# A change to a kernel

A Trainium2 kernel in Tile. Each change is traced through the code before it is run; then its result is given, and at the end why.

## The inputs

From the reference program:

~~~python
D_MODEL = 1024
BATCH = 1
SEQ = 1024
DEPTH = 1
CTX_LEN = 256
GRID_W = 64
MLA_HEADS = 8
NOPE_DIM = 64
ROPE_DIM = 32
V_DIM = 64
QK_DIM = NOPE_DIM + ROPE_DIM
Q_LORA = 256
KV_LORA = 128
MLA_WIDTH = MLA_HEADS * V_DIM
F_GROUPS = 4
F_GROUP_DIM = 128
F_WIDTH = F_GROUPS * F_GROUP_DIM
D_MIX = MLA_WIDTH + F_WIDTH
IN_SPLITS = (Q_LORA, KV_LORA, ROPE_DIM, MLA_WIDTH, F_WIDTH, F_WIDTH)
D_IN = sum(IN_SPLITS)
ROPE_BASE = 10000.0
Q_BLOCK = 128
LN_EPS = 1e-6
DEEPNORM_ALPHA = (2.0 * DEPTH) ** 0.25
DEEPNORM_BETA = (8.0 * DEPTH) ** -0.25
kernel_name = "hybrid_mla_fnet_prefix_block"
_drawn_inputs = setup_inputs
def setup_inputs(seed: int = 0) -> dict:
    key = jax.random.key(seed)
    ks = jax.random.split(key, 20)
    f32 = jnp.float32
    nrm = lambda k, shape, s: jax.random.normal(k, shape, f32) * s
    return {
        "x": nrm(ks[0], (BATCH, SEQ, D_MODEL), 1.0),
        "c": nrm(ks[1], (BATCH, D_MODEL), 1.0),
        "ctx": nrm(ks[2], (BATCH, CTX_LEN, D_MODEL), 1.0),
        "c_ctx": nrm(ks[3], (D_MODEL,), 1.0),
        "w_ada": nrm(ks[4], (DEPTH, D_MODEL, 3 * D_MODEL), 0.5 * D_MODEL ** -0.5),
        "b_ada": nrm(ks[5], (DEPTH, 3 * D_MODEL), 0.02),
        "w_in": nrm(ks[6], (DEPTH, D_MODEL, D_IN), D_MODEL ** -0.5),
        "b_in": nrm(ks[7], (DEPTH, D_IN), 0.02),
        "q_norm_g": 1.0 + nrm(ks[8], (DEPTH, Q_LORA), 0.02),
        "w_q_up": nrm(ks[9], (DEPTH, Q_LORA, MLA_HEADS * QK_DIM), Q_LORA ** -0.5),
        "kv_norm_g": 1.0 + nrm(ks[10], (DEPTH, KV_LORA), 0.02),
        "w_kv_up": nrm(ks[11], (DEPTH, KV_LORA, MLA_HEADS * (NOPE_DIM + V_DIM)), KV_LORA ** -0.5),
        "w_fourier": nrm(ks[12], (DEPTH, F_WIDTH, F_WIDTH), F_WIDTH ** -0.5),
        "b_fourier": nrm(ks[13], (DEPTH, F_WIDTH), 0.02),
        "w_out": nrm(ks[14], (DEPTH, D_MIX, D_MODEL), DEEPNORM_BETA * D_MIX ** -0.5),
        "b_out": nrm(ks[15], (DEPTH, D_MODEL), 0.02),
        "post_ln_g": 1.0 + nrm(ks[16], (DEPTH, D_MODEL), 0.02),
        "post_ln_b": nrm(ks[17], (DEPTH, D_MODEL), 0.02),
    }
def setup_inputs(seed=0):
    import zlib
    import numpy as np
    out = dict(_drawn_inputs(seed))
    spreads = {}
    factors = {'ctx': 8.0,
     'c_ctx': 8.0,
     'b_ada': 8.0,
     'b_in': 8.0,
     'q_norm_g': 8.0,
     'w_q_up': 8.0,
     'kv_norm_g': 8.0,
     'w_kv_up': 3.114,
     'b_fourier': 64.0,
     'b_out': 22.193,
     'post_ln_g': 7.963,
     'post_ln_b': 8.226}
    for name, (base, spread) in spreads.items():
        noise = np.random.default_rng([zlib.crc32(name.encode()), seed]).standard_normal(out[name].shape)
        drawn = base * np.exp(spread * noise) if base else spread * noise
        out[name] = __import__('jax').numpy.asarray(drawn.astype(out[name].dtype))
    for name, factor in factors.items():
        out[name] = (out[name] * factor).astype(out[name].dtype)
    return out
~~~

## The kernel

This version passes the check below. Parts that the changes do not touch are left out, as marked.

~~~python
import math
from contextlib import ExitStack
import numpy as np
import concourse.bass as bass
import concourse.tile as tile
from concourse import mybir
from concourse.masks import make_identity
from concourse._compat import with_exitstack
F32 = mybir.dt.float32
F32R = mybir.dt.float32r
F16 = mybir.dt.float16
BF16 = mybir.dt.bfloat16
# ... lines 13 to 17 left out
PSUM = bass.MemoryType.PSUM
P = 128
D = 1024
T = 1024
TC = 256
HEADS = 8
QK = 96
# ... lines 25 to 33 left out
SEQ = "h0' s S0b f ga S0a P0 S1a P1 S1c S0c m0 l0' gv S1b c0 x1' h1' t0 Ra m1 Rv x0 c1 t1 l1' f ga gv".split()
PVL = eval('[[0,1,2,3,4],[5,6,7,8,9]]')
TABP = eval('(("to", 0),)')
HI_CUTS = (((0, 1280, 'a'),), ((0, 1280, 'a'),))
LO_CUTS = (((0, 1280, 'p'),), ((0, 1280, 'p'),))
RBE = 'p'
GME = 'p'
LAST = {30: "oe h0' S0b S0a P0 S1a P1 S1c S0c m0 l0' S1b c0 x1' T1a' T1b' t0 U1a' T1c' Ra m1 Rv x0 c1 t1 U1b' U1c'".split(),
        31: "x1' E T0a' T0b' P0 U0a' T0c' P1 U0b' U0c' Ra Rv s T1a' T1b' U1a' E T1c' U1b' U1c' s r".split(),
# ... lines 43 to 55 stand in the diff
STEPS = {18: (("w", 0, 0), ("m", 4), ("m", 5)), 21: (("w", 1, 0), ("m", 6), ("m", 7)), 29: (("w", 0, 1),)}
# ... lines 57 to 63 stand in the diff
BP = False
BQ = {"0": False, "1": True, "v": "v"}['0']
BV = False
BACC = {'dynamic_dma_scratch_size': int('1024')}
LIFT = 15.0 * math.log(2.0)
@with_exitstack
def tile_hybrid_block(ctx: ExitStack, tc: tile.TileContext, a, out, dbg=None):
    nc = tc.nc
    const = ctx.enter_context(tc.tile_pool(name="const", bufs=1))
    big = ctx.enter_context(tc.tile_pool(name="big", bufs=NU4))
    small = ctx.enter_context(tc.tile_pool(name="small", bufs=2))
    def u4(shape, dt, name):
        return big.tile(shape, dt, tag="u4", name=name)
# ... lines 77 to 87 stand in the diff
        rest.append((hi, lo, src))
    def lo_v():
        hi, lo, src = rest.pop()
        nc.vector.tensor_tensor(out=lo, in0=src, in1=hi.bitcast(F32), op=ALU.subtract)
    def value(hi):
        return hi.bitcast(F32) if hi.dtype == F32R else hi
    def split_ps(hi, lo, ps, scale=None):
        if scale is None:
            nc.scalar.activation(out=hi, in_=ps, func=AF.Copy)
            nc.vector.tensor_tensor(out=lo, in0=ps, in1=value(hi), op=ALU.subtract)
        else:
            nc.scalar.activation(out=hi, in_=ps, func=AF.Copy, scale=scale)
            nc.vector.scalar_tensor_tensor(out=lo, in0=ps, scalar=scale, in1=value(hi),
                                           op0=ALU.mult, op1=ALU.subtract)
    def rsqrt(y, v, n):
        hv = small.tile([P, n], F32, tag="rs_v", name="rs_v")
        t = small.tile([P, n], F32, tag="rs_t", name="rs_t")
        nc.scalar.activation(out=t, in_=v, func=AF.Sqrt, bias=eps)
        nc.vector.tensor_scalar(out=hv, in0=v, scalar1=EPS, scalar2=-0.5, op0=ALU.add, op1=ALU.mult)
        nc.vector.reciprocal(out=y, in_=t)
        if n == 1:
            nc.vector.scalar_tensor_tensor(out=t, in0=y, scalar=hv, in1=y, op0=ALU.mult, op1=ALU.mult)
        else:
            nc.vector.tensor_tensor(out=t, in0=y, in1=y, op=ALU.mult)
            nc.vector.tensor_tensor(out=t, in0=t, in1=hv, op=ALU.mult)
        nc.vector.scalar_tensor_tensor(out=y, in0=t, scalar=1.5, in1=y, op0=ALU.add, op1=ALU.mult)
    def ln_stats(mv, xt):
        st = small.tile([P, 2, 6], F32, tag="bn", name="bn")
        for i in range(2):
            nc.vector.bn_stats(out=st[:, i, :], in_=xt[:, i * 512:(i + 1) * 512])
        nc.vector.bn_aggr(out=mv, in_=st)
    def dump(name, ap):
        if dbg is not None and name in dbg:
            nc.sync.dma_start(out=dbg[name], in_=ap)
    def mm3(ps, pairs, start=True):
        n = len(pairs)
        for i, (sh, sl, mh, ml) in enumerate(pairs):
            nc.tensor.matmul(ps, lhsT=sh, rhs=mh, start=(start and i == 0), stop=False)
            nc.tensor.matmul(ps, lhsT=sh, rhs=ml, start=False, stop=False)
            nc.tensor.matmul(ps, lhsT=sl, rhs=mh, start=False, stop=(i == n - 1))
    cols = const.tile([P, 51], F32, name="cols")
    nc.sync.dma_start(out=cols, in_=a["cols"])
# ... lines 130 to 135 stand in the diff
    make_identity(nc, ident)
    sel4 = const.tile([P, 4], F32, name="sel4")
    nc.vector.tensor_tensor(out=sel4[:, 0:2], in0=ident[:, 0:2], in1=ident[:, 32:34], op=ALU.add)
    nc.vector.tensor_tensor(out=sel4[:, 2:4], in0=ident[:, 64:66], in1=ident[:, 96:98], op=ALU.add)
    tr_ctx, ps_ctx, start_ctx = ExitStack(), ExitStack(), ExitStack()
    pools["tr"] = tr_ctx.enter_context(tc.tile_pool(name="ps_tr", bufs=3, space=PSUM, reuse_waits="tile"))
    pools["mm"] = ps_ctx.enter_context(tc.tile_pool(name="ps_mm", bufs=5, space=PSUM, reuse_waits="tile"))
    init = start_ctx.enter_context(tc.tile_pool(name="init", bufs=int("18"), reuse_waits="tile"))
    sc32 = init.tile([P, 8, 32], F32, tag="sc32", name="sc32", bufs=1)
# ... lines 145 to 148 left out
    def mm(name):
        return pools["mm"].tile([P, 512], F32, tag="mm", name=name)
# ... lines 151 to 155 left out
    class WBlock:
# ... lines 157 to 161 left out
        def load_half(self, kh):
            raw = i4([P, 4, 256], f"wr{self.col}_{kh}") if self.late else u4([P, 4, 256], F32, f"wr{self.col}_{kh}")
            nc.sync.dma_start(out=raw, in_=w_in[:, 4 * kh:4 * kh + 4, self.col:self.col + 256])
            self.raw[kh] = raw
        def split(self, kh, act=False, k0=0, k1=4):
            if k0 == 0:
                self.parts = (u4([P, 4, 256], F32R, f"wh{self.col}_{kh}"),
                              u4([P, 4, 256], F32R, f"wl{self.col}_{kh}"))
            hi, lo = self.parts
            (split_ps if act else split)(hi[:, k0:k1], lo[:, k0:k1], self.raw[kh][:, k0:k1])
            for k in range(k0, k1):
                self.hi[4 * kh + k] = hi[:, k, :]
                self.lo[4 * kh + k] = lo[:, k, :]
    class WPack:
# ... lines 176 to 186 left out
        def split(self, kh, i, how=None, p0=0, p1=4):
            if p0 == 0:
                self.parts = (u4([P, 4, 256], F32R, f"wh{kh}{i}"), u4([P, 4, 256], F32R, f"wl{kh}{i}"))
            hi, lo = self.parts
            (how or split)(hi[:, p0:p1], lo[:, p0:p1], self.raw[kh, i][:, p0:p1])
            for p in range(p0, p1):
                k, b = divmod(4 * i + p, 3)
                self.blocks[b].hi[4 * kh + k] = hi[:, p, :]
                self.blocks[b].lo[4 * kh + k] = lo[:, p, :]
    mod = const.tile([P, 8, 4], F32, name="mod")
    w_mod = a["w_ada"].rearrange("(k p) (s c) -> p k s c", p=P, s=3)
    GROUPS = [(i,) for i in range(8)]
    ada, ada_ps, ada_rows = {}, {}, {}
    def load_group(g):
        n = P * len(GROUPS[g])
        kk = 512 // n
        c0 = P * GROUPS[g][0]
        for k0 in range(0, 8, kk):
            w = i4([P, kk, 2, n], f"wada{g}_{k0}")
            for j in range(2):
                nc.sync.dma_start(out=w[:, :, j], in_=w_mod[:, k0:k0 + kk, j, c0:c0 + n])
            for i in range(kk):
                ada[g, k0 + i] = w[:, i]
    def ada_mms(g):
        n = P * len(GROUPS[g])
        ps = ada_ps[g] = tr(f"ada{g}")
# ... lines 213 to 217 left out
        row = small.tile([P, 256], F32, tag="h", name="row", bufs=4)
        nc.scalar.activation(out=row[:, 0:n], in_=ps[:, 0:n], func=AF.Copy)
        ada_rows[g] = row
    def ada_out(g):
        row, pt, m = ada_rows[g], ada_ps[g][:, 256:264], len(GROUPS[g])
        for i in range(m):
            nc.tensor.matmul(pt[:, 4 * i:4 * i + 4], lhsT=row[:, i * P:(i + 1) * P], rhs=sel4, start=True, stop=True)
        pv = pt[:, 0:4 * m].rearrange("p (i j) -> p i j", j=4)
        d0 = GROUPS[g][0]
        dts = slice(d0, d0 + m)
        nc.vector.tensor_tensor(out=mod[:, dts, 0:2], in0=pv[:, :, 0:2],
                                in1=bada[:, d0:d0 + m].unsqueeze(2).to_broadcast([P, m, 2]), op=ALU.add)
        nc.vector.scalar_tensor_tensor(out=mod[:, dts, 2:4], in0=pv[:, :, 2:4], scalar=1.0,
                                       in1=bada[:, 8 + d0:8 + d0 + m].unsqueeze(2).to_broadcast([P, m, 2]),
                                       op0=ALU.add, op1=ALU.add)
    def norm_factors(tiles, which, mv=None):
        n = len(tiles)
        if mv is None:
            mv = small.tile([P, n, 2], F32, tag="mv", name=f"mv_{which}")
            for i, t in enumerate(tiles):
                ln_stats(mv[:, i, :], t)
        nm = small.tile([P, n], F32, tag="nm", name=f"nm_{which}")
        nc.vector.tensor_scalar_mul(nm, mv[:, :, 0], -1.0)
        rs = small.tile([P, n], F32, tag="rs", name=f"rs_{which}")
        rsqrt(rs, mv[:, :, 1], n)
        return nm, rs
    def layer_norm(tiles, which, engines=("v",)):
        layer_norm_apply(tiles, norm_factors(tiles, which), engines)
    def layer_norm_apply(tiles, factors, engines=("v",), cs=slice(0, D)):
        nm, rs = factors
        for i, t in enumerate(tiles):
            eng = {"v": nc.vector, "g": nc.gpsimd}[engines[i % len(engines)]]
            eng.tensor_scalar(out=t[:, cs], in0=t[:, cs], scalar1=nm[:, i:i + 1], scalar2=rs[:, i:i + 1],
                              op0=ALU.add, op1=ALU.mult)
    def modulate(tiles, dt, which, hi, lo):
        n = len(tiles) * P
        pt = tr(f"h{which}_{dt}")
# ... lines 255 to 265 left out
    def fm_mms(ps, w, m, half, ks, parts=range(3)):
# ... lines 267 to 273 left out
    def x_tr(half, dt, ts=range(4)):
        if ts[0] == 0:
            xps[half, dt] = tr(f"x{half}_{dt}")
        pt = xps[half, dt]
# ... lines 278 to 312 left out
        ps, hs, bias = fps[g, half], slice(512 * half, 512 * half + 512), bfm[:, 4 + g:5 + g]
# ... lines 314 to 328 left out
    dram = ctx.enter_context(tc.tile_pool(name="dram", bufs=1, space=bass.MemoryType.DRAM))
    gsum = dram.tile([2, 512], F32, name="gsum")
# ... lines 331 to 335 left out
        ps = tr(f"gate{cs[0]}")
# ... lines 337 to 454 left out
    for b in range(1, 4):
# ... lines 456 to 463 left out
        else:
            for k2 in range(4):
# ... lines 466 to 468 left out
                for k in range(2):
                    wt_hi.append(hi[:, k, :])
                    wt_lo.append(lo[:, k, :])
# ... lines 472 to 474 left out
    for t in range(2):
        ct = i4([P, D], f"ctx{t}")
        nc.sync.dma_start(out=ct, in_=a["ctx"][t * P:(t + 1) * P, :])
        c_t.append(ct)
    btm = i4([P, 416], "btm")
    nc.sync.dma_start(out=btm, in_=a["b_in"][:, 0:416].to_broadcast([P, 416]))
# ... lines 481 to 483 left out
    ssq = const.tile([P, 8], F32, name="ssq")
    ssk = const.tile([P, 10], F32, name="ssk")
    rq = const.tile([P, 8], F32, name="rq")
    rk = const.tile([P, 10], F32, name="rk")
    rcos = const.tile([P, 8, 32], F32, name="rcos")
    rsin = const.tile([P, 8, 32], F32, name="rsin")
    nc.sync.dma_start(out=rcos, in_=a["rcos"])
    nc.sync.dma_start(out=rsin, in_=a["rsin"])
    def rope(dst, src, cos, sin, n, eng):
        t2 = small.tile([P, n, 32], F32, tag=f"rope{n}", name="rope", bufs=2 if n == 2 else 3)
        eng.tensor_tensor(out=dst, in0=src, in1=cos, op=ALU.mult)
        for hf in range(2):
            o, s = slice(16 * hf, 16 * hf + 16), slice(16 - 16 * hf, 32 - 16 * hf)
            eng.tensor_tensor(out=t2[:, :, o], in0=src[:, :, s], in1=sin[:, :, o], op=ALU.mult)
        nc.gpsimd.tensor_tensor(out=dst, in0=dst, in1=t2, op=ALU.add)
# ... lines 499 to 502 left out
    def token_tile(t):
        ps = mm(f"tm{t}")
        if t < 8:
            sl = slice(t % 4 * P, (t % 4 + 1) * P)
            mm3(ps[:, 0:416], [(hT[k, t // 4][:, 0, sl], hT[k, t // 4][:, 1, sl], wt_hi[k], wt_lo[k]) for k in range(8)])
            nc.vector.tensor_tensor(out=pt_(t), in0=ps[:, 0:416], in1=btm, op=ALU.add)
        else:
            sl = slice((t - 8) * P, (t - 7) * P)
            mm3(ps[:, 0:256], [(hc_hi[k // 4][:, k % 4, sl], hc_lo[k // 4][:, k % 4, sl],
                                wt_hi[k][:, 160:416], wt_lo[k][:, 160:416]) for k in range(8)])
            nc.vector.tensor_tensor(out=pt_(t)[:, 160:416], in0=ps[:, 0:256], in1=btm[:, 160:416], op=ALU.add)
        sq = small.tile([P, 512], F32, tag="h", name="sq", bufs=4)
# ... lines 515 to 517 left out
    def normalise(t0, t1):
        ts = slice(t0, t1)
        if t0 < 8:
            nc.vector.tensor_scalar_mul(ssq[:, ts], ssq[:, ts], 1.0 / 256)
            rsqrt(rq[:, ts], ssq[:, ts], t1 - t0)
        nc.vector.tensor_scalar_mul(ssk[:, ts], ssk[:, ts], 1.0 / 128)
        rsqrt(rk[:, ts], ssk[:, ts], t1 - t0)
        for t in range(t0, t1):
# ... lines 526 to 528 left out
        for t in range(t0, t1, 2):
# ... lines 530 to 532 left out
            else:
                nc.gpsimd.tensor_scalar(out=dst, in0=src, scalar1=1.0, scalar2=0.0, op0=ALU.mult, op1=ALU.add)
    def latents_t(hf):
        cs = slice(512 * hf, 512 * hf + 512)
        for kt in range(2):
            pt = tr(f"qt{kt}{hf}")
            for i in range(4):
                nc.tensor.transpose(pt[:, i * P:(i + 1) * P], pt_(4 * hf + i)[:, kt * P:(kt + 1) * P], ident)
            split_ps(qT_hi[kt][:, cs], qT_lo[kt][:, cs], pt, scale=qg[:, kt:kt + 1])
        pt = tr(f"ckt{hf}")
        for i in range(4):
            nc.tensor.transpose(pt[:, i * P:(i + 1) * P], pt_(4 * hf + i)[:, 256:384], ident)
        split_ps(ck_hi[:, cs], ck_lo[:, cs], pt, scale=kg)
# ... lines 546 to 553 left out
    for kt in range(2):
        raw = u4([P, 768], F32, f"wqr{kt}")
        nc.sync.dma_start(out=raw, in_=a["w_q_up"][kt * P:(kt + 1) * P, :])
        hi = u4([P, 768], F32R, f"wqh{kt}")
        lo = u4([P, 768], F32R, f"wql{kt}")
        split(hi, lo, raw)
        wq.append((hi, lo))
# ... lines 561 to 573 left out
    dft = const.tile([P, P], F32, name="dft")
# ... lines 575 to 580 left out
    nc.gpsimd.memset(wnr, 0.0)
    for r in range(6):
        r0 = 32 * (r // 2) + 4 * (r % 2)
        nc.sync.dma_start(out=wnr[r0:r0 + 4, :], in_=a["wfn"])
    def map_weights():
        wp = u4([P, 2, 512], F32, "wp")
        wm = u4([P, 2, 512], F32, "wm")
        nc.gpsimd.tensor_tensor(out=wp, in0=wfa, in1=wfr, op=ALU.add)
# ... lines 589 to 596 stand in the diff
        wp_hi, wp_lo, wm_hi, wm_lo = map_weights()
    qps = {}
    def q_mms(t, hg):
        sl = slice(t * P, (t + 1) * P)
        ps = mm(f"qup{t}{hg}")
        cs = slice(384 * hg, 384 * hg + 384)
        mm3(ps[:, 0:384], [(qT_hi[k][:, sl], qT_lo[k][:, sl], wq[k][0][:, cs], wq[k][1][:, cs])
                           for k in range(2)])
        qps[t, hg] = ps
    def q_out(t, hg):
        ps = qps[t, hg]
        pv = ps[:, 0:384].rearrange("p (h d) -> p h d", d=QK)
        nc.scalar.activation(out=q_sb[hg][:, :, t, 0:64], in_=pv[:, :, 0:64], func=AF.Copy)
        rope(q_sb[hg][:, :, t, 64:96], pv[:, :, 64:96], rcos[:, t, :].unsqueeze(1).to_broadcast([P, 4, 32]),
             rsin[:, t, :].unsqueeze(1).to_broadcast([P, 4, 32]), 4, nc.vector)
    with tc.manual_schedule(engines={ET.PE}):
# ... lines 613 to 617 left out
        pt = tr("cktc")
        for i in range(2):
            nc.tensor.transpose(pt[:, i * P:(i + 1) * P], pt_(8 + i)[:, 256:384], ident)
        split_ps(ckc[:, 0, :], ckc[:, 1, :], pt[:, 0:256], scale=kg)
        start_ctx.close()
        mid_ctx = ExitStack()
        pools["e"] = mid_ctx.enter_context(tc.tile_pool(name="epool", bufs=2, reuse_waits="tile"))
        qpool = mid_ctx.enter_context(tc.tile_pool(name="qpool", bufs=2, reuse_waits="tile"))
        q_sb = [qpool.tile([P, 4, 8, QK], F32, tag="q", name=f"q_sb{i}") for i in range(2)]
        def tables(nm, NK):
            tabs = []
            for ty in range(2):
# ... lines 630 to 632 left out
                for hf in range(2):
                    split(hi[:, 2 * hf:2 * hf + 2], lo[:, 2 * hf:2 * hf + 2], raw[:, 2 * hf:2 * hf + 2], nc.gpsimd if (nm, ty) in TABP else None)
                tabs.append([(hi[:, nt], lo[:, nt]) for nt in range(4)])
# ... lines 636 to 644 left out
    if WP == 2:
        wp_hi, wp_lo, wm_hi, wm_lo = map_weights()
    if WP == 1:
        wp_hi, wp_lo, wm_hi, wm_lo = map_weights()
# ... lines 649 to 653 left out
    split(wk[:, 0, :], wk[:, 1, :], wkr[:, 0, :])
# ... lines 655 to 659 left out
    def on_act(f):
        late["a"].append(f) if late["on"] else f()
    def on_dve(f):
        late["v"].append(f) if late["on"] else f()
    def evac(hi, lo, ps, pool, scale=None):
        if not pool:
            sc = 1.0 if scale is None else scale
            on_act(lambda: nc.scalar.activation(out=hi, in_=ps, func=AF.Copy, scale=sc))
            if scale is None:
                on_dve(lambda: nc.vector.tensor_tensor(out=lo, in0=ps, in1=value(hi), op=ALU.subtract))
            else:
                on_dve(lambda: nc.vector.scalar_tensor_tensor(out=lo, in0=ps, scalar=sc, in1=value(hi),
                                                              op0=ALU.mult, op1=ALU.subtract))
# ... lines 673 to 676 left out
        t = small.tile([P, 512], F32, tag="h", name="sp", bufs=4)
# ... lines 678 to 681 left out
        nc.gpsimd.tensor_scalar(out=hi, in0=tv, scalar1=1.0, scalar2=0.0, op0=ALU.mult, op1=ALU.add)
        (nc.vector if pool == "v" else nc.gpsimd).tensor_tensor(out=lo, in0=tv, in1=value(hi), op=ALU.subtract)
    def build_kt(pair, c, pool):
        ms = slice(pair * P, (pair + 1) * P)
        n = 512 if c < 2 else 256
        pt = tr(f"kt{pair}{c}")
        src = ((ck_hi[:, 512 * c:512 * c + 512], ck_lo[:, 512 * c:512 * c + 512]) if c < 2
               else (ckc[:, 0, :], ckc[:, 1, :]))
        mm3(pt[:, 0:n], [(wk[:, 0, ms], wk[:, 1, ms], *src)])
        for e in range(2):
            s = (2 * pair + e) % NSET
            if c < 2:
                hi, lo = KTh[s][0:64, 512 * c:512 * c + 512], KTl[s][0:64, 512 * c:512 * c + 512]
            else:
# ... lines 696 to 709 stand in the diff
                  wv[:, 1, 256 * grp:256 * grp + 256])])
        vt = V[grp, i2 // 2][:, i2 % 2].rearrange("p i h l c -> p (i h) l c")
        evac(vt[:, :, 0, :], vt[:, :, 1, :], pt.rearrange("p (a c) -> p a c", c=64), pool)
    QTs = {}
    def build_qt(h, half, pool):
        pt = tr(f"qh{h}{half}")
        for i in range(4):
            nc.tensor.transpose(pt[0:QK, i * P:(i + 1) * P], q_sb[h // 4][:, h % 4, 4 * half + i, :], ident)
        QT = u4([P, 2, 512], F32R, f"QT{h}{half}")
        evac(QT[0:QK, 0, :], QT[0:QK, 1, :], pt[0:QK, :], pool, -SCALE)
# ... lines 720 to 722 left out
    def key_rope():
        for s in range(NSET):
            KTh.append(u4([P, T], F32R, f"KTh{s}"))
            KTl.append(u4([P, T], F32R, f"KTl{s}"))
            if s == 0:
                c0 = u4([P, 2, 2, TC], F32R, "KTc0")
        KTc.extend([c0[:, 0], c0[:, 1], ckc_k1[:, 1]])
        for hf in range(3):
            n = 4 if hf < 2 else 2
            pt = tr(f"krt{hf}")
            for i in range(n):
                nc.tensor.transpose(pt[0:96, i * P:(i + 1) * P], kr[:, 4 * hf + i, :], ident)
            if hf < 2:
                cs = slice(512 * hf, 512 * hf + 512)
                split_ps(KTh[0][64:96, cs], KTl[0][64:96, cs], pt[64:96, :])
            else:
                split_ps(KTc[0][64:96, 0, :], KTc[0][64:96, 1, :], pt[64:96, 0:256])
# ... lines 740 to 744 left out
    for par in range(2):
        pq = []
        for nt in range(4):
# ... lines 748 to 753 left out
            else:
                if nt % 2 == 0:
                    t2 = pools["e"].tile([P, 2, 2, 2, 4, 64], F32R, tag="ET", name=f"pqs{par}{nt}", bufs=ETB)
                t = t2[:, nt % 2]
            pv = ps.rearrange("p (g t c) -> p t g c", t=2, c=64)
            split_ps(t[:, :, 0], t[:, :, 1], pv)
            pq.append(t.rearrange("p t h g c -> p t h (g c)"))
        pqs.append(pq)
    four = []
    nyq = pools["e"].tile([72, 2, 258], F32R, tag="EH", name="nyq", bufs=EHB)
    nc.gpsimd.memset(nyq.bitcast(F32), 0.0)
    wn = pools["e"].tile([72, 2, 512], F32R, tag="EH", name="wn", bufs=EHB)
    for rows, to in ((slice(0, 64), 0), (slice(64, 72), 1)):
        nc.gpsimd.tensor_scalar(out=wn[rows, to], in0=wnr[rows], scalar1=1.0, scalar2=0.0, op0=ALU.mult, op1=ALU.add)
    nc.vector.tensor_tensor(out=wn[64:72, 0], in0=wnr[64:72], in1=wn[64:72, 1].bitcast(F32), op=ALU.subtract)
# ... lines 769 to 774 left out
    for par, NK in enumerate((258, 256)):
        if WP == 3 and par == 1:
            wp_hi, wp_lo, wm_hi, wm_lo = map_weights()
        if KR == 2 - par:
            first_keys()
        if par == 1:
            tabs.append(tables("to", NK))
# ... lines 782 to 784 left out
        else:
            both = pools["e"].tile([P, 2, 2, 2, NK], F32R, tag="ET", name="ABT1", bufs=ETB)
            AT, BT = both[:, 0], both[:, 1]
        NT_ = nyq[:, par]
        for ty, dst in ((0, AT), (1, BT)):
            tab = tabs[par][ty]
            for gp in range(2):
                ps = mm(f"pd{par}{ty}{gp}")
                cs = slice(P * gp, P * gp + P)
                mm3(ps[:, 0:NK], [(pq[nt][:, ty, 0, cs], pq[nt][:, ty, 1, cs], *tab[nt]) for nt in range(4)])
                split_ps(dst[:, gp, 0, :], dst[:, gp, 1, :], ps[:, 0:NK])
            if ty == 0:
# ... lines 797 to 804 left out
                nc.vector.tensor_tensor(out=NT_[32:40, 0:NK], in0=ps[0:8, 0:NK], in1=value(NT_[0:8, 0:NK]), op=ALU.subtract)
        four.append((AT, BT, NT_))
        if par == 0:
            wsq = small.tile([P, 512], F32R, tag="h", name="wsq", bufs=4)
            nc.scalar.activation(out=wsq, in_=wkr[:, 1, :], func=AF.Square, scale=kg)
            ones = small.tile([P, P], F32R, tag="h", name="ones", bufs=4)
# ... lines 811 to 814 left out
            vscale = const.tile([P, 2, 4], F32, name="vscale")
            vp = vscale[:, 0]
            nc.scalar.activation(out=vp, in_=vnorm[:, 0:8:2], func=AF.Sqrt)
            nc.vector.tensor_scalar(out=vp, in0=vp, scalar1=1e-18, scalar2=2.0 ** -10, op0=ALU.max, op1=ALU.mult)
            nc.vector.tensor_single_scalar(out=vp.bitcast(I32), in_=vp.bitcast(I32), scalar=0x7F800000, op=ALU.bitwise_and)
            nc.vector.reciprocal(out=vscale[:, 1], in_=vp)
        if par == 1:
            vrow = mm("vrow")
            dg = small.tile([P, 512], F32R, tag="h", name="dg", bufs=4)
# ... lines 824 to 826 left out
            nc.vector.tensor_tensor(out=wkr[:, 1, :], in0=wkr[:, 1, :], in1=vrow, op=ALU.mult)
            split(wv[:, 0, :], wv[:, 1, :], wkr[:, 1, :])
    def fourier_out(par, m, alloc):
        AT, BT, NT_ = four[par]
        NK = (258, 256)[par]
        ms = slice(m * P, (m + 1) * P)
        pa, pb = alloc(f"pa{par}{m}"), alloc(f"pb{par}{m}")
        nc.tensor.matmul(pa[:, 0:NK], lhsT=wn[:, 0, ms], rhs=NT_[:, 0:NK], start=True, stop=False)
        mm3(pa[:, 0:NK], [(wp_hi[:, gp, ms], wp_lo[:, gp, ms], AT[:, gp, 0, :], AT[:, gp, 1, :])
                          for gp in range(2)], False)
        mm3(pb[:, 0:NK], [(wm_hi[:, gp, ms], wm_lo[:, gp, ms], BT[:, gp, 0, :], BT[:, gp, 1, :])
                          for gp in range(2)])
        ta = small.tile([P, 512], F32, tag="h", name="ta", bufs=4)
        nc.scalar.activation(out=ta[:, 0:NK], in_=pa[:, 0:NK], func=AF.Identity, bias=bfo[:, m:m + 1])
        mf = mixf[m]
        if par == 0:
            outs = ((slice(0, 513, 2), 0, 257, ALU.subtract), (slice(1022, 512, -2), 1, 256, ALU.add))
        else:
            outs = ((slice(1, 512, 2), 0, 256, ALU.subtract), (slice(1023, 512, -2), 0, 256, ALU.add))
        for ks, r0, r1, op in outs:
            tf = small.tile([P, 512], F32, tag="h", name="tf", bufs=4)
            nc.vector.tensor_tensor(out=tf[:, r0:r1], in0=ta[:, r0:r1], in1=pb[:, r0:r1], op=op)
            nc.gpsimd.tensor_tensor(out=mf[:, ks], in0=tf[:, r0:r1], in1=mf[:, ks], op=ALU.mult)
        return ta
    if KR == 0:
        first_keys()
    for par, NK in enumerate((258, 256)):
        for m in range(4 if par == 0 else 2):
            ta = fourier_out(par, m, mm)
# ... lines 856 to 862 stand in the diff
    class Pair:
        def __init__(self, n):
            self.n, self.h, self.pr = n, n // 4, n % 4
            self.grp, self.e = self.h // 4, self.h % 2
            self.E, self.EH, self.ET = [None, None], [None, None], None
            self.mx = None
            self.po = None
            self.pt = {}
        def q(self, j):
            QT = QTs[self.h, self.pr // 2]
            qs = slice(((2 * self.pr + j) % 4) * P, ((2 * self.pr + j) % 4) * P + P)
            return QT[0:QK, 0, qs], QT[0:QK, 1, qs]
        def s_lat(self, j, c):
            s = self.h % NSET
            if c < 2:
                cs = slice(512 * c, 512 * c + 512)
                k, to = (KTh[s][0:QK, cs], KTl[s][0:QK, cs]), SL[j][:, cs]
            else:
                k, to = (KTc[s][0:QK, 0, :], KTc[s][0:QK, 1, :]), SC[:, 256 * j:256 * j + 256]
            mm3(to, [(*self.q(j), *k)])
        def minimum(self, j, src, dst, c):
            nc.vector.tensor_scalar(out=dst, in0=src, scalar1=0.0, scalar2=3e38, op0=ALU.add, op1=ALU.min,
                                    accum_out=self.mx[:, c:c + 1])
        def max_lat(self, j):
            if j == 0:
                self.mx = small.tile([P, 6], F32, tag="mx", name="mx")
            self.E[j] = u5([P, 1280], F32, "E")
            self.minimum(j, SL[j], self.E[j][:, 0:1024], 2 + j)
        def max_ctx(self, j):
            self.minimum(j, SC[:, 256 * j:256 * j + 256], self.E[j][:, 1024:1280], 4 + j)
        def bias(self, j):
            nc.vector.tensor_scalar(out=self.mx[:, j:j + 1], in0=self.mx[:, 2 + j:3 + j], scalar1=self.mx[:, 4 + j:5 + j],
                                    scalar2=LIFT, op0=ALU.min, op1=ALU.add)
# ... lines 896 to 899 left out
        def hi(self, j):
            self.EH[j] = pools["e"].tile([P, 2, 1280], F16, tag="EH", name="EH", bufs=EHB)
            for c0, c1, eng in HI_CUTS[j]:
                o, i = self.EH[j][:, 0, c0:c1], self.E[j][:, c0:c1]
                if eng == "a":
                    nc.scalar.activation(out=o, in_=i, func=AF.Copy)
                else:
                    {"v": nc.vector, "p": nc.gpsimd}[eng].tensor_scalar(out=o, in0=i, scalar1=1.0, scalar2=0.0,
                                                                        op0=ALU.mult, op1=ALU.add)
        def lo(self, j):
            for c0, c1, eng in LO_CUTS[j]:
                cs = slice(c0, c1)
                {"v": nc.vector, "p": nc.gpsimd}[eng].tensor_tensor(
                    out=self.EH[j][:, 1, cs], in0=self.E[j][:, cs], in1=self.EH[j][:, 0, cs], op=ALU.subtract)
            self.weights_t()
            nc.sync.dma_start(out=self.ET[:, j], in_=self.EH[j].rearrange("p l k -> p (l k)"), transpose=True)
        def weights_t(self):
            if self.ET is None:
                self.ET = pools["e"].tile([P, 2, 20, P], F16, tag="ET", name="ET", bufs=ETB)
        def on_pe(self, j):
            return (self.n, j) in ON_PE
        def e_tr(self, j, c):
            self.weights_t()
            kts = KCUT[c]
            pt = self.pt[j, c] = tr("et")
            for i, kt in enumerate(kts):
                nc.tensor.transpose(pt[:, i * P:(i + 1) * P], self.E[j][:, kt * P:(kt + 1) * P], ident)
        def e_out(self, j, c, what="av"):
            k0, n = KCUT[c][0], len(KCUT[c])
            pt = self.pt[j, c][:, 0:n * P].rearrange("p (k q) -> p k q", q=P)
            hi, lo = self.ET[:, j, k0:k0 + n], self.ET[:, j, 10 + k0:10 + k0 + n]
            if "a" in what:
                nc.scalar.activation(out=hi, in_=pt, func=AF.Copy)
            if "v" in what:
# ... lines 934 to 940 stand in the diff
                for kt in kts:
                    v = V[self.grp, kt // 4][:, kt // 2 % 2, kt % 2, self.h % 4]
                    t, d = 10 * hl + kt, 20
                    e = tiles[:, t:t + d + 1:d, :]
                    if hl == 0:
                        nc.tensor.matmul(po, lhsT=v.rearrange("p l c -> p (l c)"), rhs=e, start=(kt == 0), stop=False)
                    else:
                        g = kt % 2
                        nc.tensor.matmul(po[64 * g:64 * g + 64], lhsT=v[:, 0], rhs=e, start=False,
                                         stop=(kt >= 8), tile_position=(0, 64 * g))
        def pv_top(self):
            mine, other = self.rows()
            self.pvt = small.tile([P, 512], F32, tag="h", name="pvt", bufs=4)
            nc.scalar.activation(out=self.pvt[mine, 0:256], in_=self.po[other, 0:256], func=AF.Copy)
            if RP:
                nc.scalar.activation(out=self.pvt[mine, 256:512], in_=self.po[mine, 0:256], func=AF.Copy)
        def rows(self):
            e = self.e
            return slice(64 * e, 64 * e + 64), slice(64 - 64 * e, 128 - 64 * e)
        def pv_out(self):
            mine, other = self.rows()
            (nc.gpsimd if RP else nc.vector).tensor_tensor(
                out=ats[self.h // 2][mine, 256 * self.pr:256 * self.pr + 256],
                in0=self.pvt[mine, 256:512] if RP else self.po[mine, 0:256], in1=self.pvt[mine, 0:256], op=ALU.add)
    ats, sums, rinv, rbs = {}, {}, {}, {}
    def sum_rows(h):
        rinv[h] = small.tile([P, 8], F32, tag="ri", name="ri", bufs=3)
        nc.vector.reciprocal(out=rinv[h], in_=sums[h])
    def finish_rows(pair, half):
        rb = small.tile([P, 4, 2, 64], F32, tag="h", name="rb", bufs=4)
        for e in range(2):
            o, i = rb[:, :, e, :], rinv[2 * pair + e][:, 4 * half:4 * half + 4].unsqueeze(2).to_broadcast([P, 4, 64])
            if RBE == "a":
                nc.scalar.activation(out=o, in_=i, func=AF.Copy)
            else:
                nc.gpsimd.tensor_scalar(out=o, in0=i, scalar1=1.0, scalar2=0.0, op0=ALU.mult, op1=ALU.add)
        rbs[pair, half] = rb
    def finish_pair(pair, half):
        hs = slice(512 * half, 512 * half + 512)
        rb = rbs[pair, half]
        pt = tr(f"r{pair}{half}")
        for i in range(4):
            nc.tensor.transpose(pt[:, i * P:(i + 1) * P], rb[:, i].rearrange("p a b -> p (a b)"), ident)
        def out():
            nc.vector.scalar_tensor_tensor(out=gm[pair][:, hs], in0=pt, scalar=vscale[:, 0, pair:pair + 1],
                                           in1=gm[pair][:, hs], op0=ALU.mult, op1=ALU.mult)
            {'v': nc.vector, 'p': nc.gpsimd}[GME].tensor_tensor(out=gm[pair][:, hs], in0=ats[pair][:, hs], in1=gm[pair][:, hs], op=ALU.mult)
# ... lines 988 to 990 left out
    def gate_rows():
        g = u4([P, D], F32, "gate")
        for j in range(2):
            nc.sync.dma_start(out=g[:, 512 * j:512 * j + 512], in_=gsum[j:j + 1, :].to_broadcast([P, 512]))
        gate.append(g)
    raws = {}
    def load_wo(kt, alloc=None):
        raws[kt] = alloc(f"wor{kt}") if alloc else u4([P, D], F32, f"wor{kt}")
        nc.sync.dma_start(out=raws[kt], in_=a["w_out"][kt * P:(kt + 1) * P, :])
    def prep(kt, n=1, part=None, how=None):
        part = part or (lambda name: u4([P, D], F32R, name))
        src = mixf[kt - 4] if kt >= 4 else gm[kt]
        cs = [slice(D // n * i, D // n * (i + 1)) for i in range(n)]
# ... lines 1004 to 1023 left out
    def rest_lo():
        while pending:
            hi, lo, raw = pending.pop(0)
            nc.vector.tensor_tensor(out=lo, in0=raw, in1=value(hi), op=ALU.subtract)
    def fo_steps(what, i, c=None):
        tiles = []
        def step(k):
# ... lines 1031 to 1034 left out
            nc.gpsimd.tensor_scalar(out=hi, in0=raw, scalar1=1.0, scalar2=0.0, op0=ALU.mult, op1=ALU.add)
            pending.append((hi, lo, raw))
        return [lambda k=k: step(k) for k in range(2)]
    def fo_whole(what, i, c=None):
        def step():
            rest_lo()
            raw, hi, lo = fo_parts(what, i, c)
            split_ps(hi, lo, raw)
# ... lines 1043 to 1052 stand in the diff
        if not unit["todo"]:
            if not queue:
# ... lines 1055 to 1079 stand in the diff
            return [w[:, c[0]:c[1]] for w in wo[kt]]
        h = c[0] // 512
        return [w[:, c[0] - 512 * h:c[1] - 512 * h] for w in w_fo[kt, h]]
    def out_mms(ps, t, i, cuts=HALVES):
        sl = slice(t * P, (t + 1) * P)
        kt = ORDER[i]
        mh, ml = mix[kt][0][:, sl], mix[kt][1][:, sl]
        for st, j in ((mh, 0), (mh, 1), (ml, 0)):
            for c in cuts:
                apart = c[0] < 512 and t in BESIDE
                if apart and i < 4:
                    continue
                nc.tensor.matmul(ps[c], lhsT=st, rhs=w_of(kt, c)[j], start=(i == 4 * apart and st is mh and j == 0),
                                 stop=(i == 7 and st is ml))
    def po_t(t):
        if t % 4 < 2:
# ... lines 1096 to 1102 stand in the diff
    for h in range(HEADS - 1):
        if h % 2:
            for c in range(3):
                fills[4 * h + FT['k'][c]].append(lambda c=c, p=(h + 1) // 2: build_kt(p, c, BP))
        for hf in range(2):
# ... lines 1108 to 1115 stand in the diff
    fills[FT['g']].append(gate_rows)
    pairs = {n: Pair(n) for n in range(NP)}
    def start_head(h):
        if h % 2 == 0:
            ats[h // 2] = u4([P, T], F32, f"at{h}")
        sums[h] = small.tile([P, 8], F32, tag="sums", name="sums")
    steps, pss = [], {}
    early = [(t, i) for i in range(4) for t in range(2)]
# ... lines 1124 to 1127 left out
    warm = small.tile([P, 1], F32, tag="warm", name="warm")
    nc.scalar.activation(out=warm, in_=ta[:, 0:1], func=AF.Exp, scale=0.0)
    p0 = pairs[0]
    with tc.manual_schedule(engines={ET.PE}):
        VA, VB = eval('(1,3)')
        for i2 in range(VA):
            build_v(0, i2, False)
        p0.s_lat(0, 0)
# ... lines 1136 to 1142 stand in the diff
            p0.max_ctx(0)
        if "t0'" not in SEQ:
            p0.bias(0)
        if "x0'" not in SEQ:
            p0.exp(0)
        if "h0'" not in SEQ and not p0.on_pe(0):
            p0.hi(0)
        if "l0'" not in SEQ and not p0.on_pe(0):
# ... lines 1151 to 1154 left out
        for i2 in range(VB, 3):
            build_v(0, i2, False)
        if "m1'" not in SEQ:
            p0.max_lat(1)
        if "c1'" not in SEQ:
            p0.max_ctx(1)
        if "t1'" not in SEQ:
            p0.bias(1)
        if "x1'" not in SEQ:
            p0.exp(1)
        if "h1'" not in SEQ:
            p0.hi(1)
# ... lines 1167 to 1173 stand in the diff
        for n in range(NP + LAG):
            nxt, prv = pairs.get(n + 1), pairs.get(n - LAG)
            h = n // 4
            if nxt is not None and (n + 1) % 4 == 0:
                start_head((n + 1) // 4)
            fill = fills[n]
            for kt, r, _ in INSIDE:
                if n == r:
# ... lines 1182 to 1184 left out
            for st in STEPS.get(n, ()):
                steps += fo_steps(*st)
# ... lines 1187 to 1190 left out
            for kt, _, r in INSIDE:
                if n == r:
                    steps += prep(kt)
            for op in LAST.get(n, SEQ):
# ... lines 1195 to 1200 left out
                if c in "SmctxhlPRTU" and who is None:
                    continue
                if c in "hlTU" and who.on_pe(k) != (c in "TU"):
                    continue
                if c == "S":
                    for hf in range(3):
                        if len(op) == 2 or op[2] == "abc"[hf]:
                            who.s_lat(k, hf)
# ... lines 1209 to 1216 left out
                elif op == "ga" or op == "gv":
                    for ab in ("a" if op == "ga" else "av"):
# ... lines 1219 to 1229 left out
                elif c == "P":
                    lst = PVL[int(op[1])]
                    who.pv(lst, first=lst[0] == 0, last=lst[-1] == 9)
                elif c == "R":
                    who.pv_out() if op == "Rv" else who.pv_top()
                elif c == "r":
                    sum_rows(HEADS - 1)
                    for hf in range(2):
                        finish_rows(HEADS // 2 - 1, hf)
# ... lines 1239 to 1250 left out
                elif op == "oe":
                    beside_out()
                elif c == "E":
                    if n >= NP - 1 and early:
                        t, i = early.pop(0)
                        done.add((t, i))
# ... lines 1257 to 1267 left out
            if n == NP + LAG - 1:
                for hf in range(2):
                    finish_pair(HEADS // 2 - 1, hf)
# ... lines 1271 to 1275 left out
    tail = ctx.enter_context(tc.tile_pool(name="tail", bufs=8, reuse_waits="tile"))
# ... lines 1277 to 1280 left out
    for kt in range(len(INSIDE), 4):
# ... lines 1282 to 1285 left out
    nc.sync.dma_start(out=bo, in_=a["b_out"].to_broadcast([P, D]))
    nc.gpsimd.tensor_tensor(out=bo, in0=bo, in1=gate[0], op=ALU.mult)
    lng = tl("lng")
    nc.sync.dma_start(out=lng, in_=a["post_ln_g"].to_broadcast([P, D]))
    lnb = tl("lnb")
    nc.sync.dma_start(out=lnb, in_=a["post_ln_b"].to_broadcast([P, D]))
# ... lines 1292 to 1314 left out
    def finish(t, ps):
# ... lines 1316 to 1318 left out
        for c0, c1, more in (((0, 512, acc[t]), (512, D, bo[:, 512:D])) if t in acc else ((0, D, bo),)):
# ... lines 1320 to 1323 left out
        st = small.tile([P, 3, 6], F32, tag="bnf", name="bnf")
# ... lines 1325 to 1360 left out
        ps = po_t(t)
# ... lines 1362 to 1364 left out
    ps = dict(zip(((0, 512), (512, 768), (768, 1024)),
                  (tr("o70"), SC[:, 0:256], SL[0][:, 0:256])))
# ... lines 1367 to 1371 left out
def _constants():
# ... lines 1373 to 1378 left out
    st = np.sin(2 * np.pi * ((c * j) % 128) / 128) * s
# ... lines 1380 to 1432 left out
~~~

## The check

Each version is built for the chip and then run in the instruction-level simulator with its race detector on. The run must end, and the outputs must be finite and agree with the reference within bounds. A version can fail by a data race, a semaphore race, a deadlock, NaN or inf, wrong values, a read of memory that it has not written, or a refusal by the build. The simulator fills memory that was never written with NaN and refuses most reads of bytes that still belong to an earlier tile. Tile gives a tile its slot at its first write; tiles of one tag take their slots in the order in which the code first writes them, while other ready work may be reordered; a deadlock over slots is found when the kernel is built.

## Change 1, to the kernel above

~~~diff
--- before.py
+++ after.py
@@ -43,13 +43,13 @@
         32: "E E s s P0 P1 Ra Rv E E s s".split(),
         33: "E P0 P1 Ra Rv E".split()}
 SEQ_S = "h0' S0b f ga S0a P0 S1a P1 S1c S0c m0 s l0' gv S1b c0 x1' h1' t0 Ra m1 Rv x0 c1 t1 s l1' f ga gv".split()
-SEQ_O = "h0' S0b f ga S0a P0 S1a P1 S1c S0c m0 oe s l0' gv S1b c0 x1' h1' o t0 Ra m1 Rv x0 c1 t1 s l1' f ga gv o".split()
+SEQ_O = "h0' S0b f ga S0a P0 S1a P1 S1c S0c m0 oe s l0' gv S1b c0 x1' h1' o t0 Ra m1 Rv x0 c1 t1 s l1' f ga gv oe o".split()
 for _n in range(18, 22):
     LAST[_n] = SEQ_S
 for _n in range(22, 30):
     LAST[_n] = SEQ_O
 for _n in (22, 23):
-    LAST[_n] = [op for i, op in enumerate(SEQ_O) if op != "o" or i < len(SEQ_O) - 1]
+    LAST[_n] = SEQ_O[:-1]
 LAST[28] = SEQ_O + ["o"]
 BESIDE = (3, 4, 5, 6, 7)
 LOADS = {17: ((0, 0),), 20: ((1, 0),), 28: ((0, 1),), 29: ((1, 1),)}
@@ -57,7 +57,7 @@
 INSIDE = ((0, 31, 32), (1, 31, 33))
 NHI = int('8')
 EB = int('3')
-FT = eval("{'k': [0, 0, 1], 'q': [1, 2], 'r': 4, 'p': [5, 5], 'v': [11, 14, 15, 16, 17], 'g': 33}")
+FT = eval("{'k': [-1, 0, 1], 'q': [1, 2], 'r': 4, 'p': [6, 7], 'v': [13, 15, 15, 16, 17], 'g': 33}")
 ETB = int('3')
 LAG = int('2')
 EHB = int('3')
@@ -77,11 +77,14 @@
     def u5(shape, dt, name):
         return pools["e"].tile(shape, dt, tag="E", name=name, bufs=EB)
     pools = {}
-    def tr(name):
-        return pools["tr"].tile([P, 512], F32, tag="tr", name=name)
+    def tr(name, tag="tr"):
+        return pools["tr"].tile([P, 512], F32, tag=tag, name=name, bufs=NBANKS[tag])
+    def pv_bank(name):
+        return tr(name, "pv")
     def split(hi, lo, src, eng=None):
         nc.gpsimd.tensor_scalar(out=hi, in0=src, scalar1=1.0, scalar2=0.0, op0=ALU.mult, op1=ALU.add)
         (eng or nc.vector).tensor_tensor(out=lo, in0=src, in1=hi.bitcast(F32), op=ALU.subtract)
+    NBANKS = {"tr": 3}
     rest = []
     def hi_v(hi, lo, src):
         nc.vector.tensor_scalar(out=hi, in0=src, scalar1=1.0, scalar2=0.0, op0=ALU.mult, op1=ALU.add)
@@ -130,6 +133,8 @@
     cc, bada, bfm, qg, kg, bfo = (cols[:, c0:c1] for c0, c1 in ((0, 16), (16, 32), (32, 44), (44, 46), (46, 47), (47, 51)))
     lift = const.tile([P, 1], F32, name="lift")
     nc.vector.memset(lift, LIFT)
+    ones1 = const.tile([P, P], F32R, name="ones1")
+    nc.gpsimd.memset(ones1.bitcast(F32), 1.0)
     eps = const.tile([P, 1], F32, name="eps")
     nc.vector.memset(eps, EPS)
     ident = const.tile([P, P], F32, name="ident")
@@ -589,8 +594,8 @@
         nc.gpsimd.tensor_tensor(out=wm, in0=wfa, in1=wfr, op=ALU.subtract)
         wp_hi, wp_lo = u4([P, 2, 512], F32R, "wph"), u4([P, 2, 512], F32R, "wpl")
         wm_hi, wm_lo = u4([P, 2, 512], F32R, "wmh"), u4([P, 2, 512], F32R, "wml")
-        split(wp_hi, wp_lo, wp)
-        split(wm_hi, wm_lo, wm)
+        split(wp_hi, wp_lo, wp, nc.gpsimd)
+        split(wm_hi, wm_lo, wm, nc.gpsimd)
         return wp_hi, wp_lo, wm_hi, wm_lo
     WP = int('1')
     if WP == 0:
@@ -696,14 +701,14 @@
                 hi, lo = KTc[s][0:64, 0, :], KTc[s][0:64, 1, :]
             evac(hi, lo, pt[64 * e:64 * e + 64, 0:n], pool)
     V = {}
-    def build_v(grp, i2, pool):
+    def build_v(grp, i2, pool, alloc=tr):
         if grp == 0 and i2 % 2 == 0:
             V[grp, i2 // 2] = u4([P, 2, 2, 4, 2, 64], F16, f"V{grp}{i2}")
         elif i2 == 0:
             v = qpool.tile([P, 5, 2, 4, 2, 64], F16, tag="q", name="V1")
             for i in range(0, 5, 2):
                 V[grp, i // 2] = v[:, i:min(i + 2, 5)]
-        pt = tr(f"v{grp}{i2}")
+        pt = alloc(f"v{grp}{i2}")
         for i in range(2):
             mm3(pt[:, 256 * i:256 * i + 256],
                 [(ck(2 * i2 + i, 0), ck(2 * i2 + i, 1), wv[:, 0, 256 * grp:256 * grp + 256],
@@ -856,7 +861,8 @@
     ps_ctx.close()
     tr_ctx.close()
     at_ctx = ExitStack()
-    pools["tr"] = at_ctx.enter_context(tc.tile_pool(name="ps_tr2", bufs=3, space=PSUM, reuse_waits="tile"))
+    pools["tr"] = at_ctx.enter_context(tc.tile_pool(name="ps_tr2", bufs=2, space=PSUM, reuse_waits="tile"))
+    NBANKS.update(tr=2, pv=1)
     ps_s = at_ctx.enter_context(tc.tile_pool(name="ps_s", bufs=1, space=PSUM, reuse_waits="tile"))
     SL = [ps_s.tile([P, 1024], F32, tag=f"SL{j}", name=f"SL{j}") for j in range(2)]
     SC = ps_s.tile([P, 512], F32, tag="SC", name="SC")
@@ -934,7 +940,7 @@
                 nc.vector.tensor_tensor(out=lo, in0=pt, in1=hi, op=ALU.subtract)
         def pv(self, kts, first=False, last=False):
             if first:
-                self.po = tr("pv")
+                self.po = pv_bank("pv")
             po = self.po[:, 0:256]
             tiles = self.ET.rearrange("p j t q -> p (j t) q")
             for hl in range(2):
@@ -1043,10 +1049,15 @@
         return [step]
     gb = []
     def gate_half():
-        g = u4([P, 2, 512], F32, "gb")
-        nc.sync.dma_start(out=g[:, 0], in_=gsum[0:1, :].to_broadcast([P, 512]))
-        nc.sync.dma_start(out=g[:, 1], in_=a["b_out"][:, 0:512].to_broadcast([P, 512]))
-        gb.append(g)
+        g = u4([P, 2, 512], F32R, "gb")
+        nc.sync.dma_start(out=g[:, 0].bitcast(F32), in_=gsum[0:1, :].to_broadcast([P, 512]))
+        b = small.tile([P, 512], F32, tag="h", name="b", bufs=4)
+        nc.sync.dma_start(out=b[0:1], in_=a["b_out"][:, 0:512])
+        nc.gpsimd.memset(g[:, 1].bitcast(F32), 0.0)
+        hi, lo = g[0:1, 1], g[32:33, 1]
+        nc.gpsimd.tensor_scalar(out=hi, in0=b[0:1], scalar1=1.0, scalar2=0.0, op0=ALU.mult, op1=ALU.add)
+        nc.gpsimd.tensor_tensor(out=lo, in0=b[0:1], in1=value(hi), op=ALU.subtract)
+        gb.append((g[:, 0].bitcast(F32), g[:, 1]))
     acc, unit = {}, {"ps": None, "todo": [], "out": []}
     queue = list(BESIDE)
     def beside():
@@ -1055,25 +1066,25 @@
                 return
             t = queue.pop(0)
             unit["ps"] = tr(f"fo{t}")
-            unit["todo"] = [(t, kt, j) for kt in range(4, 8) for j in range(3)]
-        for _ in range(4):
+            unit["todo"] = [(t, 0, 0)] + [(t, kt, j) for kt in range(4, 8) for j in range(3)]
+        for _ in range(min(5, len(unit["todo"]))):
             t, kt, j = unit["todo"].pop(0)
+            if kt == 0:
+                nc.tensor.matmul(unit["ps"], lhsT=ones1, rhs=gb[0][1], start=True, stop=False)
+                continue
             sl = slice(t * P, (t + 1) * P)
             st, w = mix[kt][j // 2][:, sl], w_fo[kt, 0][j % 2]
-            nc.tensor.matmul(unit["ps"], lhsT=st, rhs=w, start=(kt == 4 and j == 0), stop=(kt == 7 and j == 2))
+            nc.tensor.matmul(unit["ps"], lhsT=st, rhs=w, start=False, stop=(kt == 7 and j == 2))
         if not unit["todo"]:
             unit["out"].append((t, unit["ps"]))
     def beside_out():
         while unit["out"]:
             t, ps = unit["out"].pop(0)
-            if not acc:
-                nc.gpsimd.tensor_tensor(out=gb[0][:, 1], in0=gb[0][:, 1], in1=gb[0][:, 0], op=ALU.mult)
             i = BESIDE.index(t)
             if i % 2 == 0:
                 unit["acc"] = u4([P, 2, 512], F32, f"acc{i}")
             acc[t] = unit["acc"][:, i % 2]
-            nc.vector.tensor_tensor(out=acc[t], in0=ps, in1=gb[0][:, 0], op=ALU.mult)
-            nc.gpsimd.tensor_tensor(out=acc[t], in0=acc[t], in1=gb[0][:, 1], op=ALU.add)
+            nc.vector.tensor_tensor(out=acc[t], in0=ps, in1=gb[0][0], op=ALU.mult)
     HALVES = ((0, 512), (512, 1024))
     def w_of(kt, c):
         if kt < 4:
@@ -1096,7 +1107,7 @@
             return {c: SL[t % 4][:, c[0]:c[1]] for c in HALVES}
         if t % 4 == 2:
             return {c: tr(f"o{t}{c[0]}") for c in HALVES}
-        return {HALVES[0]: SC, HALVES[1]: tr(f"o{t}")}
+        return {HALVES[0]: SC, HALVES[1]: pv_bank(f"o{t}")}
     NP = 4 * HEADS
     fills = {n: [] for n in range(NP + LAG)}
     fills[0] = [lambda: build_qt(0, 1, False)] + [lambda i2=i2: build_v(0, i2, False) for i2 in range(3, 5)]
@@ -1108,8 +1119,8 @@
             fills[4 * h + FT['q'][hf]].append(lambda hf=hf, h1=h + 1: build_qt(h1, hf, BQ))
         if h % 2:
             p = h // 2
-            fills[4 * h + FT['r']].append(lambda p=p: (finish_rows(p, 0), finish_rows(p, 1)))
             for hf in range(2):
+                fills[4 * h + FT['r'] + hf].append(lambda hf=hf, p=p: finish_rows(p, hf))
                 fills[4 * h + FT['p'][hf]].append(lambda hf=hf, p=p: finish_pair(p, hf))
     for i, n in enumerate(FT['v']):
         fills[n].append(lambda i=i: build_v(1, i, BV))
@@ -1136,7 +1147,7 @@
         p0.s_lat(0, 1)
         p0.s_lat(0, 2)
         for i2 in range(VA, VB):
-            build_v(0, i2, False)
+            build_v(0, i2, False, (tr, pv_bank)[i2 % 2])
         if "m0'" not in SEQ:
             p0.max_lat(0)
         if "c0'" not in SEQ:
@@ -1167,7 +1178,7 @@
         if "l1'" not in SEQ:
             p0.lo(1)
         for m in range(2, 4):
-            fourier_out(1, m, tr)
+            fourier_out(1, m, lambda name: tr(name, "pv" if name[:2] == "pa" else "tr"))
     for m in range(4):
         dump(f"mixf{m}", mixf[m])
     with tc.manual_schedule(engines={{'P': ET.PE, 'V': ET.DVE, 'A': ET.Activation, 'G': ET.Pool, 'S': ET.SP}[c] for c in MAN}):
~~~

### Trace

1. The diff, in its order.
   - `SEQ_O` gains an `oe` before its last `o`; `LAST[22]` and `LAST[23]` become `SEQ_O[:-1]`.
   - `FT` moves the fills for K tables, finished pairs and V.
   - `tr` takes a tag and a count from `NBANKS`; `pv_bank` is tag `pv`.
   - A constant `ones1` [128,128] F32R is added.
   - The `map_weights` subtractions move to GpSimd.
   - `build_v` takes `alloc`; the pool `ps_tr2` becomes 2 `tr` banks plus 1 `pv` bank.
   - `gate_half` builds the output bias as two rows of an F32R operand; `beside` adds a bias matmul; `beside_out` loses two GpSimd operations.
   - `po_t`, `finish_rows`, the starting V builds and the last two `fourier_out` calls are adjusted.

2. PSUM space. The first phase holds 3 `tr` plus 5 `mm`, 8 banks, since `NBANKS` starts as `{"tr": 3}`. The second holds `tr` 2, `pv` 1, two `SL` tiles of 4 KiB (4 banks) and `SC` 1: 8 banks. `NBANKS.update(tr=2, pv=1)` stands directly after the new pool opens, and every printed `pv_bank` call comes later. The closure finds `NBANKS` at call time. Fits exactly.

3. Can the `pv` bank block itself? Before the loop, `build_v(0, 1)` takes it (index 1 of `(tr, pv_bank)`), and its evacuation frees it. Then `pa12`, freed by the activation into `ta` and, through `outs`, leaving `pb12` in `tr`; then `pa13`. In the loop, `P0` opens `po`, while `Ra` and `Rv` close it in the same trip. Each next writer needs only reads that come earlier in the code. At the end `po_t(3)` takes it after the last `Rv` at trip 33. No cycle.

4. Do two `tr` banks suffice while `beside` holds one? A unit has 1 + 12 = 13 entries, and `min(5, len)` takes 5, 5, 3: three `o` per unit. Trips 22 to 29 hold 1, 1, 2, 2, 2, 2, 3, 2 = 15 `o`, exactly five units.
   - Trip 24: the middle `o` ends unit 3; the last `oe` drains it before the last `o` opens unit 4.
   - Trip 25 ends unit 4; trip 26 drains it at `m0 oe`, before its next `o`.
   - Trip 27: the middle `o` ends unit 5, the last `oe` drains, and `o` opens unit 6.
   - Trip 28: the middle `o` reaches 10, the last ends unit 6, and the extra `o` opens unit 7. Both `tr` banks are held now.
   - Trip 29: an `f` stands before `oe`. Does it request a bank? `fills[29]` is empty: the last `q` fill is 4·6+2 = 26 and the last `p` fill 4·5+7 = 27. So `oe` drains unit 6 first.
   - Trip 30 starts with `oe`, ahead of `T1a'` and `T1b'`.
   The old three banks also gave one to `po`, so the share is unchanged.

5. K tables, one trip earlier: `build_kt(1, 0)` at trip 3. It writes the sets of heads 2 and 3. With the three entries of `KTc`, head 3 takes set 0, head 0's. Unit 3's scores run in trip 2, because unprimed `S` operations serve the next unit. Trip 3 scores unit 4, head 1, set 1. Trips 11 and 19 repeat this: heads 2 and 4 have finished their scores in trips 10 and 18. Early enough and not too early.

6. V at trips 13, 15, 15, 16, 17. Its tile takes the slot of `q_sb[0]`, whose last reader is `build_qt(3, 1)` at trip 10. The first reader of group 1 is unit 16, at trip 18. Trip 13 carries three fills, k, q and v; the old trip 9 carried three too (p, p, q), and the code that empties the list is left out.

7. `finish_rows` split at 4h+4 and 4h+5, with `finish_pair` at 4h+6 and 4h+7. Each `rb` is written two trips before its transposes. Tag `h` has 4 slots: two `rb`, one `pvt`, and at most one `b` make 4. For half 1 of pair 0, units 6 and 7 have their `Rv` at trips 8 and 9, before trip 11. The `rinv` ring of 3 holds heads 0 and 1 until trip 9, when head 2's sums are not complete. Holds.

8. The output rows `at{h}` now stay live up to two trips longer: `at4` until trip 27 rather than 25, while `acc0` is first written at the end of trip 24. Could tag `u4` run out and deadlock? `NU4`, the `fo_parts` tiles and the loads are left out, so the count cannot be formed. In trips 28 to 30 both remaining loads and `acc2`, `acc4` come after `at4` is released, so the later load looks at least as heavy. Open, not shown to fail.

9. `gate_half` operands. Who writes `g[:, 1]`? A memset covers all 128 rows; row 0 then gets the rounded bias, and row 32 the remainder. Row 0 of `b` is written by the DMA before both reads. The remainder reads partition 0 and writes partition 32, on GpSimd. The Trainium skill gives core k partitions 16k to 16k+15 for ordinary compute and does not say whether an output may start elsewhere than its inputs; 32 is a quadrant start. It does say that consecutive Pool instructions are no barrier between cores: the memset of row 32 and the later write from the subtraction overlap the same bytes, so Tile's dependence tracking orders them by semaphore. No unwritten byte is read.

10. The bias arithmetic. `ones1` as weights sums the 128 rows of `g[:, 1]`, giving hi + lo in each output row. The matmul has `start=True` over 512 columns, one full bank, and all 12 others have `start=False`, the last with `stop`. Then acc = (bias + sums)·gate, equal to the old sums·gate + bias·gate. `finish` reads `acc[t]` the same way. The operands are F32R as in the other split products; memset through `bitcast(F32)` into a matmul operand also occurs for `nyq`.

11. Is `gb[0]` filled before the first `o`? It was first needed at trip 25's `oe`; now at trip 22's middle `o`. The call of `gate_half` is in left-out lines, so the printed lines do not settle this. A later call would be a Python index error in the build.

12. Remaining: the `map_weights` subtractions on GpSimd use SBUF operands only, which is legal. `ones1` adds 512 bytes per partition; the total cannot be formed. `po_t` for tiles 2 and 6 takes both `tr` banks after the pair transposes are drained; `o70` follows tile 6's reads.

13. Weighing: no printed line leads to a fault. The open points are the place of `gate_half`, SBUF space, `u4` slots and the GpSimd output at partition 32 with inputs at partition 0. The riskiest new access is the bias matmul's read of `g[:, 1]`, closed by the full memset and the two row writes; the tightest bank count, trip 28, closes through the empty `fills[29]`. A pass is forecast.

Verdict before the run: it passes the check (chance of passing: 73 in 100).

### Result

The version passed the check. It also gave the right result on a Trainium2 chip.

## Why change 1 passed

A near version failed with a data race:

~~~text
PsumBankConflict: PSUM bank conflict (core 0): PE WRITE(fo3_4509) and the earlier PE WRITE(fo3_4509) both use PSUM bank 1, partitions 0-31, and nothing orders them: the earlier instruction is PE instruction #2903 and engine PE is only synchronized with PE instructions through #2840. PSUM collision: two Tensor Engine matmuls from different row tiles (stationary operands at SBUF partitions 0 and 32, tiling mode 32x128) write the same PSUM bank quadrant (partitions 0-127 and 0-127) without ordering. The PE array runs different row tiles of one tiling mode concurrently; on trn2 this is NRT error 1004 (PSUM_COLLISION) at 4 or more fp32 columns per matmul and silently wrong sums at 1-2 columns.
[cut]
~~~

From that version to this one:

~~~diff
--- before.py
+++ after.py
@@ -134,5 +134,5 @@
     lift = const.tile([P, 1], F32, name="lift")
     nc.vector.memset(lift, LIFT)
-    ones1 = const.tile([33, P], F32R, name="ones1")
+    ones1 = const.tile([P, P], F32R, name="ones1")
     nc.gpsimd.memset(ones1.bitcast(F32), 1.0)
     eps = const.tile([P, 1], F32, name="eps")
@@ -1054,8 +1054,9 @@
         b = small.tile([P, 512], F32, tag="h", name="b", bufs=4)
         nc.sync.dma_start(out=b[0:1], in_=a["b_out"][:, 0:512])
+        nc.gpsimd.memset(g[:, 1].bitcast(F32), 0.0)
         hi, lo = g[0:1, 1], g[32:33, 1]
         nc.gpsimd.tensor_scalar(out=hi, in0=b[0:1], scalar1=1.0, scalar2=0.0, op0=ALU.mult, op1=ALU.add)
         nc.gpsimd.tensor_tensor(out=lo, in0=b[0:1], in1=value(hi), op=ALU.subtract)
-        gb.append((g[:, 0].bitcast(F32), hi, lo))
+        gb.append((g[:, 0].bitcast(F32), g[:, 1]))
     acc, unit = {}, {"ps": None, "todo": [], "out": []}
     queue = list(BESIDE)
@@ -1066,10 +1067,9 @@
             t = queue.pop(0)
             unit["ps"] = tr(f"fo{t}")
-            unit["todo"] = [(t, 0, 0), (t, 0, 1)] + [(t, kt, j) for kt in range(4, 8) for j in range(3)]
+            unit["todo"] = [(t, 0, 0)] + [(t, kt, j) for kt in range(4, 8) for j in range(3)]
         for _ in range(min(5, len(unit["todo"]))):
             t, kt, j = unit["todo"].pop(0)
             if kt == 0:
-                r = slice(32 * j, 32 * j + 1)
-                nc.tensor.matmul(unit["ps"], lhsT=ones1[r, :], rhs=gb[0][1 + j], start=(j == 0), stop=False)
+                nc.tensor.matmul(unit["ps"], lhsT=ones1, rhs=gb[0][1], start=True, stop=False)
                 continue
             sl = slice(t * P, (t + 1) * P)
~~~

The place where the change could most easily break is the output bias, which now enters PSUM through TensorE. It is two values per column, `hi` in row 0 and `lo` in row 32 of `g[:, 1]`. The passing version keeps them in one full-height operand: `nc.gpsimd.memset(g[:, 1].bitcast(F32), 0.0)` clears all 128 rows, `ones1` is `[P, P]`, and a single matmul with `start=True` sums the rows. Every matmul into the `fo` bank then uses all 128 partitions, so none shares the array with another row tile.

The near version had `ones1` of `[33, P]` and two matmuls with `r = slice(32 * j, 32 * j + 1)`, one row each at partitions 0 and 32. The message names that pair of positions, "stationary operands at SBUF partitions 0 and 32, tiling mode 32x128", both writing `fo3` in PSUM bank 1 with no order between them.

The deciding rule is in the message and in the Trainium skill's PSUM page: different row tiles must not write one bank quadrant at the same time. The skill's TensorE page also says that matmuls complete in program order; the message does not accept that order as enough across row tiles.

The trace in hindsight. The forecast was right. Step 10 decided it: one matmul over 128 rows, giving hi + lo, with later matmuls at `start=False`. It checked the sums and flags but not the row tiles, the risk that the near run shows. Step 13 names the right matmul, yet by its read of `g[:, 1]` and not its write to PSUM, and closes it by "the full memset and the two row writes", which covers unwritten bytes only.

One detail of step 8 is false: it places `acc2` in trips 28 to 30. `acc2` belongs to unit 5, which by step 4 is drained by the last `oe` of trip 27, so `acc2` is first written at the end of trip 27, the trip that still uses `at4`. Step 8 left the slot count open in any case, so the verdict does not rest on this.

Steps 8, 11 and 12 left `u4` slots, the call of `gate_half` and the SBUF total to unprinted lines; the pass settles all three for the build and run. Step 9 left open a GpSimd output at partition 32 with inputs at 0; the right result on the chip supports it for this case, without timing every overlap.

To carry over. When a change adds matmuls on a few partitions into a PSUM bank, check the start partitions of their stationary operands: different row tiles of one tiling mode writing the same bank quadrant need an order, or the pair must be avoided, as here by one full-height matmul.
